# A change to a kernel

A Trainium2 kernel in Tile. Each change is traced through the code before it is run; then its result is given, and at the end why.

## The inputs

From the reference program:

~~~python
D_MODEL = 1024
BATCH = 1
SEQ = 1024
DEPTH = 2
N_EVEN = (DEPTH + 1) // 2
N_ODD = DEPTH // 2
HG_HEADS = 4
HG_DK = 128
HG_DV = 128
HG_WIDTH = HG_HEADS * HG_DK
HG_CHUNK = 32
CV_CH = D_MODEL - HG_HEADS * HG_DV
CV_K = 31
IN_COLS = 4 * HG_WIDTH + 2 * CV_CH
POOL_WINDOWS = (2, 4, 8, 16)
POOL_GROUPS = len(POOL_WINDOWS)
POOL_CH = D_MODEL // POOL_GROUPS
MEM_LEN = 256
XA_HEADS = 4
XA_DH = D_MODEL // XA_HEADS
D_FF = -(-(8 * D_MODEL) // (3 * 256)) * 256
ALPHA = (2 * DEPTH) ** 0.25
BETA = (8 * DEPTH) ** -0.25
LN_EPS = 1e-5
RMS_EPS = 1e-6
kernel_name = "hgrn2_conformer_pool_hybrid_deepnorm"
_drawn_inputs = setup_inputs
def setup_inputs(seed: int = 0) -> dict:
    key = jax.random.key(seed)
    ks = jax.random.split(key, 32)
    f32 = jnp.float32
    nrm = lambda k, shape, scale: jax.random.normal(k, shape, f32) * scale
    gain = lambda k, shape: 1.0 + 0.02 * jax.random.normal(k, shape, f32)
    bias = lambda k, shape: 0.02 * jax.random.normal(k, shape, f32)
    d = D_MODEL
    return {
        "x": jax.random.normal(ks[0], (BATCH, SEQ, d), f32),
        "mem": jax.random.normal(ks[1], (BATCH, MEM_LEN, d), f32),
        "lb_param": nrm(ks[2], (DEPTH + 1, HG_WIDTH), 0.1),
        "mem_ln_g": gain(ks[3], (d,)),
        "mem_ln_b": bias(ks[4], (d,)),
        "ab_w_in": nrm(ks[5], (N_EVEN, d, IN_COLS), d ** -0.5),
        "hg_norm_g": gain(ks[6], (N_EVEN, HG_HEADS * HG_DV)),
        "cv_w": nrm(ks[7], (N_EVEN, CV_K, 1, CV_CH), CV_K ** -0.5),
        "cv_b": bias(ks[8], (N_EVEN, CV_CH)),
        "cv_ln_g": gain(ks[9], (N_EVEN, CV_CH)),
        "cv_ln_b": bias(ks[10], (N_EVEN, CV_CH)),
        "ab_w_out": nrm(ks[11], (N_EVEN, d, d), BETA * d ** -0.5),
        "pool_w": nrm(ks[12], (N_ODD, POOL_GROUPS, POOL_CH, POOL_CH), BETA * POOL_CH ** -0.5),
        "pool_scale": gain(ks[13], (N_ODD, d)),
        "ln_mix_g": gain(ks[14], (DEPTH, d)),
        "ln_mix_b": bias(ks[15], (DEPTH, d)),
        "xa_wq": nrm(ks[16], (DEPTH, d, d), d ** -0.5),
        "xa_wk": nrm(ks[17], (DEPTH, d, d), d ** -0.5),
        "xa_wv": nrm(ks[18], (DEPTH, d, d), d ** -0.5),
        "xa_wo": nrm(ks[19], (DEPTH, d, d), BETA * d ** -0.5),
        "ln_xa_g": gain(ks[20], (DEPTH, d)),
        "ln_xa_b": bias(ks[21], (DEPTH, d)),
        "ffn_wg": nrm(ks[22], (DEPTH, d, D_FF), d ** -0.5),
        "ffn_wu": nrm(ks[23], (DEPTH, d, D_FF), d ** -0.5),
        "ffn_wd": nrm(ks[24], (DEPTH, D_FF, d), BETA * D_FF ** -0.5),
        "ln_ffn_g": gain(ks[25], (DEPTH, d)),
        "ln_ffn_b": bias(ks[26], (DEPTH, d)),
    }
def setup_inputs(seed=0):
    import zlib
    import numpy as np
    out = dict(_drawn_inputs(seed))
    spreads = {}
    factors = {'lb_param': 6.198,
     'mem_ln_g': 8.0,
     'mem_ln_b': 5.569,
     'hg_norm_g': 8.0,
     'cv_b': 8.0,
     'cv_ln_g': 8.0,
     'cv_ln_b': 8.0,
     'pool_scale': 8.0}
    for name, (base, spread) in spreads.items():
        noise = np.random.default_rng([zlib.crc32(name.encode()), seed]).standard_normal(out[name].shape)
        drawn = base * np.exp(spread * noise) if base else spread * noise
        out[name] = __import__('jax').numpy.asarray(drawn.astype(out[name].dtype))
    for name, factor in factors.items():
        out[name] = (out[name] * factor).astype(out[name].dtype)
    return out
~~~

## The kernel

This version passes the check below. Parts that the changes do not touch are left out, as marked.

~~~python
from contextlib import ExitStack
import concourse.bass as bass
import concourse.tile as tile
from concourse import mybir
from concourse._compat import with_exitstack
F32 = mybir.dt.float32
F32R = mybir.dt.float32r
BF16 = mybir.dt.bfloat16
U32 = mybir.dt.uint32
AF = mybir.ActivationFunctionType
ALU = mybir.AluOpType
AX = mybir.AxisListType
P = 128
S = 1024
D = 1024
DC = D // P
NT = S // P
FF = 2816
NFF = FF // P
HF = NFF // 2
MEM = 256
HEADS = 4
CH = 32
CVK = 31
DEPTH = 2
ALPHA = (2 * DEPTH) ** 0.25
LN_EPS = 1e-5
RMS_EPS = 1e-6
SM_SCALE = (D // HEADS) ** -0.5
POOL_WINDOWS = (2, 4, 8, 16)
ORDER_A = (1, 2, 5, 6, 3, 7, 4)
ORDER_D = (1, 5, 6, 3, 7, 4, 2)
ORDER_P = (1, 2, 6, 5, 7, 3, 4)
CHAIN = {1: 1, 6: 1, 7: 1, 4: 1, 5: 5, 3: 5, 2: 2}
ENDS = (4, 3, 2)
DOWN_A = {1: 0, 2: 1, 4: 2, 5: 3, 6: 4, 7: 5, 3: 6}
DOWN_B = {1: (0, 0), 5: (0, 1), 6: (1, 1), 4: (1, 0)}
AFFINE = {(1, 2): ((0, "vector"), (4, "gpsimd")), (1, 3): ((1, "vector"),), (1, 4): ((2, "vector"), (5, "gpsimd")),
          (1, 5): ((3, "vector"),), (5, 1): ((6, "gpsimd"),), (5, 3): ((7, "vector"),)}
C_LB = 0
C_HG = C_LB + 12
C_CVW = C_HG + 4
C_CVB = C_CVW + 4 * CVK
C_CLG = C_CVB + 4
C_CLB = C_CLG + 4
C_XG = C_CLB + 4
C_XB = C_XG + 8 * DEPTH
C_END = C_XB + 8 * DEPTH
K_ID = 0
K_CAUSAL = K_ID + P
K_CHUNK = K_CAUSAL + P
K_PREV = K_CHUNK + 4
K_BAND = K_PREV + 4 * 16
K_END = K_BAND + 4 * 2 * P
class Weights:
    def __init__(self, k):
        self.k = k
        self.items = []
        self.pos = self.loaded = self.split = 0
        self.split_ahead = 1
        self.lo_engine = ("vector",)
    def add(self, src, shape, scale=None, raw=False, page=False):
        self.items.append(dict(src=src, shape=shape, scale=scale, keep=raw or page, page=page))
    def load(self, parts=None):
        k, it = self.k, self.items[self.loaded]
        if it["page"]:
            it["raw"] = k.page(f"wp{self.loaded}", it["shape"])
        else:
            it["raw"] = k.raw.tile([P] + it["shape"], F32, tag="raw", name=f"raw{self.loaded}")
        if parts is None:
            k.nc.sync.dma_start(it["raw"], it["src"])
        else:
            for c in parts:
                k.nc.sync.dma_start(it["raw"][:, c, :], it["src"][:, c, :])
        self.loaded += 1
        return it["raw"]
    def parts(self):
        k, it, n = self.k, self.items[self.split], self.split
        it.pop("raw")
        it["hi"] = k.page(f"wh{n}", it["shape"], F32R)
        it["lo"] = k.page(f"wl{n}", it["shape"], F32R)
        self.split += 1
        return it["hi"], it["lo"]
    def split_next(self):
        k, it, n = self.k, self.items[self.split], self.split
        if it["keep"]:
            self.split += 1
            return
        raw = it.pop("raw")
        if it["scale"] is not None:
            r4 = raw.rearrange("p (g u) c -> p g u c", u=2)
            k.nc.vector.tensor_tensor(r4, r4, it["scale"](), op=ALU.mult)
        hi = k.page(f"wh{n}", it["shape"], F32R)
        lo = k.page(f"wl{n}", it["shape"], F32R)
        k.nc.scalar.copy(hi, raw)
        eng = getattr(k.nc, self.lo_engine[n % len(self.lo_engine)])
        eng.tensor_tensor(lo, raw, hi.bitcast(F32), op=ALU.subtract)
        it["hi"], it["lo"] = hi, lo
        self.split += 1
    def ahead(self, n_split, n_dma):
        while self.split < min(len(self.items), self.pos + n_split):
            if self.loaded <= self.split:
                self.load()
            self.split_next()
        while self.loaded < min(len(self.items), self.pos + n_dma):
            self.load()
    def take(self):
        self.ahead(1, 1)
        it = self.items[self.pos]
        self.pos += 1
        self.ahead(self.split_ahead, self.split_ahead + 3)
        return it.pop("raw") if it["keep"] else (it.pop("hi"), it.pop("lo"))
class Kern:
    def __init__(self, ctx, tc, a):
        self.tc, self.nc, self.a = tc, tc.nc, a
        nc = self.nc
        self.pool = ctx.enter_context(tc.tile_pool(name="pages", bufs=a["n_pages"]))
        self.raw = ctx.enter_context(tc.tile_pool(name="rawp", bufs=4))
        dram = ctx.enter_context(tc.tile_pool(name="dram", bufs=1, space=bass.MemoryType.DRAM))
        self.xD = [dram.tile([P, D], F32, name=f"xD{t}") for t in range(NT)]
        self.hD = [dram.tile([7, P, min(2, HF - c), 512], F32, name=f"hD{c}") for c in range(0, HF, 2)]
        self.memT = [dram.tile([P, 4, MEM], F32, name=f"memT{q}") for q in range(2)]
        self.tmp = ctx.enter_context(tc.tile_pool(name="tmp", bufs=4))
        self.small = ctx.enter_context(tc.tile_pool(name="small", bufs=16))
        self.cst = ctx.enter_context(tc.tile_pool(name="cst", bufs=1))
        self.psum = ctx.enter_context(tc.tile_pool(name="psum", bufs=8, space=bass.MemoryType.PSUM))
        self.n = 0
        self.w = Weights(self)
        self.bg = []
        self.bg2 = []
        self.bg3 = []
        self.credit = [0.0, 0.0]
        self.later = []
        self.AT = [None, None]
    def page(self, name, shape, dt=F32):
        self.n += 1
        return self.pool.tile([P] + shape, dt, tag="pg", name=f"{name}_{self.n}")
    def t2(self, name, shape, dt=F32, tag="t2", bufs=4):
        self.n += 1
        return self.tmp.tile([P] + shape, dt, tag=tag, bufs=bufs, name=f"{name}_{self.n}")
    def sm(self, name, n):
        self.n += 1
        return self.small.tile([P, n], F32, tag="sm", name=f"{name}_{self.n}")
    def ps(self, name, shape=(512,)):
        self.n += 1
        return self.psum.tile([P] + list(shape), F32, tag="ps", name=f"{name}_{self.n}")
    @staticmethod
    def _step(q, n):
        while q and n > 0:
            try:
                next(q[0])
                n -= 1
            except StopIteration:
                q.pop(0)
    def pump(self, n=1, n2=1):
        self._step(self.bg3, 1)
        for i, (q, c) in enumerate(((self.bg, n), (self.bg2, n2))):
            self.credit[i] += c
            k = int(self.credit[i])
            self.credit[i] -= k
            self._step(q, k)
    def drain(self):
        while self.bg or self.bg2:
            self.pump()
    def mm3(self, out, lh, ll, rh, rl, start, stop, more=False):
        mm = self.nc.tensor.matmul
        mm(out, ll, rh, start=start, stop=False, skip_group_check=more)
        mm(out, lh, rl, start=False, stop=False, skip_group_check=more)
        mm(out, lh, rh, start=False, stop=stop, skip_group_check=more)
    def split(self, hi, lo, src, lo_engine="vector"):
        self.nc.scalar.copy(hi, src)
        getattr(self.nc, lo_engine).tensor_tensor(lo, src, hi.bitcast(F32), op=ALU.subtract)
    def ln_params(self, g, b, n=D):
        nc = self.nc
        gt, bt = self.page("lng", [n]), self.page("lnb", [n])
        nc.sync.dma_start(gt, g.unsqueeze(0).broadcast_to([P, n]))
        nc.sync.dma_start(bt, b.unsqueeze(0).broadcast_to([P, n]))
        return gt, bt
    def rstd(self, out, var, eps):
        nc = self.nc
        nc.gpsimd.tensor_scalar(out, var, 1.0, eps, op0=ALU.mult, op1=ALU.add)
        nc.gpsimd.tensor_tensor(out, out, self.mhalf, op=ALU.pow)
    def ln_stats(self, parts, eps=LN_EPS):
        nc = self.nc
        st = self.sm("st", 6 * len(parts))
        mv = self.sm("mv", 3)
        for i, p in enumerate(parts):
            nc.vector.bn_stats(st[:, 6 * i:6 * i + 6], p)
        nc.vector.bn_aggr(mv[:, 0:2], st.rearrange("p (a b) -> p a b", b=6))
        self.rstd(mv[:, 2:3], mv[:, 1:2], eps)
        return mv
    def add_res(self, x, ps, eh, first=True, acc=None):
        sl = x[:, eh * 512:eh * 512 + 512]
        acc = None if acc is None else acc[:, eh:eh + 1]
        if first or acc is not None:
            self.nc.vector.scalar_tensor_tensor(sl, sl, ALPHA if first else 1.0, ps, op0=ALU.mult, op1=ALU.add, accum_out=acc)
        else:
            self.nc.vector.tensor_tensor(sl, sl, ps, op=ALU.add)
    def ln_a(self, x, st):
        nc = self.nc
        nc.vector.tensor_scalar(st[:, 2:3], st[:, 0:1], st[:, 1:2], -1.0 / D, op0=ALU.add, op1=ALU.mult)
        nc.scalar.activation(self.sq, x, AF.Square, bias=st[:, 2:3], accum_out=st[:, 3:4])
        nc.gpsimd.tensor_scalar(st[:, 3:4], st[:, 3:4], 1.0 / D, LN_EPS, op0=ALU.mult, op1=ALU.add)
        nc.gpsimd.tensor_tensor(st[:, 4:5], st[:, 3:4], self.mhalf, op=ALU.pow)
    def ln_b(self, x, st, gb):
        nc = self.nc
        nc.vector.scalar_tensor_tensor(x, x, st[:, 2:3], gb[0], op0=ALU.add, op1=ALU.mult)
        nc.vector.scalar_tensor_tensor(x, x, st[:, 4:5], gb[1], op0=ALU.mult, op1=ALU.add)
    def ln_n(self, x, st):
        nc = self.nc
        nc.gpsimd.tensor_tensor(st[:, 5:6], st[:, 2:3], st[:, 4:5], op=ALU.mult)
        nc.scalar.activation(x, x, AF.Identity, bias=st[:, 5:6], scale=st[:, 4:5])
    def transpose(self, out, x):
        self.nc.tensor.transpose(out, x, self.ident)
    def consts(self):
        nc, a = self.nc, self.a
        self.par = self.cst.tile([P, C_END], F32, name="par")
        nc.sync.dma_start(self.par, a["par"])
        self.kc = self.cst.tile([P, K_BAND], F32, name="kc")
        nc.sync.dma_start(self.kc, a["consts"][:, 0:K_BAND])
        self.ident = self.kc[:, K_ID:K_ID + P]
        self.causal = self.kc[:, K_CAUSAL:K_CAUSAL + P].bitcast(U32)
        self.prev = self.kc[:, K_PREV:K_PREV + 64].rearrange("p (a b) -> p a b", b=16)
        self.chmask = self.kc[:, K_CHUNK:K_CHUNK + 4]
        self.mhalf_t = self.cst.tile([P, 1], F32, name="mhalf_t")
        nc.gpsimd.memset(self.mhalf_t, -0.5)
        self.mhalf = self.mhalf_t[:, 0:1]
        self.sq = self.cst.tile([P, D], BF16, name="sq")
    def lower_bound(self):
        nc = self.nc
        lbp = self.par[:, C_LB:C_LB + 12]
        lbt = self.cst.tile([P, 32], F32, name="lbt")
# ... lines 233 to 236 left out
        for r in range(3):
            nc.vector.tensor_tensor(e[:, 4 * r:4 * r + 4], lbp[:, 4 * r:4 * r + 4], m, op=ALU.subtract)
        nc.scalar.activation(e, e, AF.Exp)
        nc.vector.tensor_tensor(s, e[:, 0:4], e[:, 4:8], op=ALU.add)
# ... lines 241 to 244 left out
    def load_xT(self):
        self.XH, self.XL = [[], []], [[], []]
        w = self.w
        dma = self.nc.sync.dma_start
        raws = [[self.page("xraw", [2, 512]) for _ in range(4)] for _ in range(2)]
        cuts = (slice(0, 1), slice(1, 2), slice(2, DC))
        r0 = w.load(cuts[:1])
        dma(raws[0][0][:, 0, :], self.a["xT"][0, 0, :, 0, :])
        for c in cuts[1:]:
            dma(r0[:, c, :], w.items[0]["src"][:, c, :])
        dma(raws[0][0][:, 1, :], self.a["xT"][0, 0, :, 1, :])
        for dp in range(1, 4):
# ... lines 257 to 261 left out
        for h in range(2):
            for dp, raw in enumerate(raws[h]):
                hi, lo = self.page("xh", [2, 512], F32R), self.page("xl", [2, 512], F32R)
                if h == 0 and dp == 0:
                    wh, wl = w.parts()
                    self.split(wh[:, cuts[0], :], wl[:, cuts[0], :], r0[:, cuts[0], :])
                    self.split(hi[:, 0, :], lo[:, 0, :], raw[:, 0, :])
                    for c in cuts[1:]:
                        self.split(wh[:, c, :], wl[:, c, :], r0[:, c, :])
                    self.split(hi[:, 1, :], lo[:, 1, :], raw[:, 1, :])
                else:
                    self.split(hi, lo, raw)
                self.XH[h].append(hi)
                self.XL[h].append(lo)
            if h == 0:
                w.split_next()
    def xT_of(self, h, kc):
        return self.XH[h][kc // 2][:, kc % 2, :], self.XL[h][kc // 2][:, kc % 2, :]
    def proj(self, banks, halves=(0, 1), pump=(1.3, 0.6), w=None, ahead=False):
        wh, wl = w or self.w.take()
        for kc in range(DC):
            for h in halves:
                xh, xl = self.xT_of(h, kc)
                self.mm3(banks[h], wh[:, kc, :], wl[:, kc, :], xh, xl, kc == 0, kc == DC - 1)
            self.pump(*pump)
            if ahead and kc in (2, 5):
                self.w.ahead(2 + (kc == 5), 4)
    def conv_taps(self, g, u):
        nc = self.nc
        acc = self.cacc[g] = self.page("cacc", [S])
        w = self.par[:, C_CVW + g * CVK:C_CVW + (g + 1) * CVK]
        nc.vector.tensor_scalar(acc, u, w[:, CVK - 1:CVK], self.par[:, C_CVB + g:C_CVB + g + 1],
                                op0=ALU.mult, op1=ALU.add)
        yield
        for s in range(1, CVK):
            j = CVK - 1 - s
            nc.vector.scalar_tensor_tensor(acc[:, s:], u[:, :S - s], w[:, j:j + 1], acc[:, s:],
                                           op0=ALU.mult, op1=ALU.add)
            yield
    def y_page(self, i, k, c):
        if (i, k, c // 2) not in self.Y:
            self.Y[i, k, c // 2] = self.page("y", [2, 512])
        return self.Y[i, k, c // 2][:, c % 2, :]
    def conv_norm(self):
        nc = self.nc
        live = {}
        for t in range(NT + 2):
            if t < NT:
# ... lines 310 to 314 left out
                yield
                nc.vector.tensor_scalar(live[t], pt, mv[:, 0:1], mv[:, 2:3], op0=ALU.subtract, op1=ALU.mult)
            yield
            if t >= 2:
                un = live.pop(t - 2)
                pb = self.ps("cvb", (4, P))
                for g in range(4):
# ... lines 322 to 348 left out
        nc.scalar.activation(kt, b, AF.Exp, scale=-1.0)
# ... lines 350 to 358 left out
    def hgrn_core(self, h, qt, kt, ke, dec, vf, sg):
# ... lines 360 to 362 left out
        live = {}
# ... lines 364 to 377 left out
        def stage_b(t):
            vk, vm, sc = live[t]
            pd = self.ps("hgd")
            nc.tensor.matmul(pd, vk[:, P:2 * P], vm.rearrange("p a b -> p (a b)"), start=True, stop=True)
            for c in range(4):
                n = 4 * t + c
                if n == S // CH - 1:
                    break
                new = self.ssp.tile([P, P], F32, tag="st", name=f"state{h}_{n}")
                nc.vector.scalar_tensor_tensor(new, sst[n], dec[:, n:n + 1], pd[:, c * P:(c + 1) * P],
                                               op0=ALU.mult, op1=ALU.add)
                sst.append(new)
# ... lines 390 to 403 left out
        def stage_d(t):
            on, po, ss = live[(t, "o")]
            nc.scalar.activation(on, po[:, 0:P], AF.Copy, scale=ss[:, 1:2])
        def stage_e(t):
            on = live.pop((t, "o"))[0]
            i, j = divmod(t, 4)
            if j == 0:
                oT[i] = self.ps("hgt")
            self.transpose(oT[i][:, j * P:(j + 1) * P], on)
            if j == 3:
                sl = slice(i * 512, i * 512 + 512)
                nc.vector.scalar_tensor_tensor(self.y_page(i, 0, h), oT[i], self.par[:, C_HG + h:C_HG + h + 1], sg[:, sl],
                                               op0=ALU.mult, op1=ALU.mult)
                self.y_ready[i] += 1
# ... lines 418 to 432 left out
    def mixer0(self):
# ... lines 434 to 437 left out
        self.ssp = self.ctx0.enter_context(self.tc.tile_pool(name="ssp", bufs=10))
        self.smb = []
        for i in range(3):
            self.smb.append(self.ssp.tile([P, P], F32, tag=f"sc{i}", bufs=1, name=f"sc{i}"))
            nc.gpsimd.memset(self.smb[i], 0.0)
        self.szero = self.ssp.tile([P, P], F32, tag="sz", bufs=1, name="szero")
        nc.gpsimd.memset(self.szero, 0.0)
        self.rmask = self.ssp.tile([P, S], BF16, tag="rm", bufs=1, name="rmask")
# ... lines 446 to 493 left out
    def out_operands(self):
        A, B = {}, {}
        for k in (1, 2):
            B[k] = [self.w.take() for _ in range(2)]
        while self.y_ready[0] < 4:
            self.pump()
        A[1] = [self.Y[0, 0, g] for g in range(2)]
        self.sides = A, B
        self.src = self.operands7(ORDER_A, lambda j, g: A[j][g], lambda j, g: B[j][g], 2)
        self.made = [next(self.src) for _ in range(2)]
    def mixer0_out(self):
# ... lines 505 to 508 left out
        A, B = self.sides
        take2 = lambda: [self.w.take() for _ in range(2)]
        Y = lambda i, k: [self.Y[i, k, g] for g in range(2)]
        def load(t):
            x[t] = self.page("x", [D])
            nc.sync.dma_start(x[t], self.a["x"][t * P:(t + 1) * P, :])
        def add(j, p, b):
            self.add_block(j, b, x[p], x[p + 4], sts[p], sts[p + 4])
            if j == 3:
                self.ln_a(x[p], sts[p])
            if j == 4:
                self.w.ahead(4 + (p + 1) // 2, 7)
                self.ln_a(x[p + 4], sts[p + 4])
                if p > 1:
                    self.ln_b(x[p + 2], sts[p + 2], gb)
        def hook(j, g):
            if j == 1:
                if g == 0:
# ... lines 527 to 557 left out
        self.last = [lambda t=t: self.ln_b(x[t], sts[t], gb) for t in (6, 7)]
# ... lines 559 to 574 left out
        for _ in range(14):
# ... lines 576 to 587 left out
    def mem_load(self):
        self.M = [self.w.take() for _ in range(2)]
# ... lines 590 to 602 left out
    def mem_k(self):
        self.KH, self.KL = [], []
        self.mem_load()
        yield from self.mem_proj(self.KH, self.KL)
    def mem_v(self, load):
        self.VH, self.VL = [], []
        if load:
            self.mem_load()
        yield from self.mem_proj(self.VH, self.VL)
        self.M = None
# ... lines 613 to 633 left out
    def combos_B(self, B, step, eng):
# ... lines 635 to 647 left out
        else:
            for g in range(2):
                tt(B[2][g], B[2][g], B[6][g], op=ALU.subtract)
            B[4] = B[2]
    def down_B(self, eng):
        tt, take = eng.tensor_tensor, self.w.take
        T, T3, B22, B21 = {}, {}, {}, {}
        def get(j, g):
            if j == 1:
                r = T[g] = take()
            elif j == 5:
                T3[g], r = take(), T[g]
                tt(r, T3[g], r, op=ALU.subtract)
            elif j == 7:
                r = T3.pop(g)
                tt(r, B22.pop(g), r, op=ALU.subtract)
            elif j == 6:
                B22[g], r = take(), T[g]
                tt(r, B22[g], r, op=ALU.subtract)
            elif j == 4:
                B21[g], r = take(), T.pop(g)
                tt(r, B21[g], r, op=ALU.subtract)
            elif j == 3:
                r = B22[g]
            else:
                r = B21.pop(g)
            return r
        return get
    def operands7(self, order, fa, fb, ng, fast=()):
        for j in order:
            for g in range(ng):
                r = []
                for f, eng in ((fa, "vector" if (j, g) in fast else "gpsimd"), (fb, "vector")):
                    src = f(j, g)
                    hi, lo = self.page("dh", list(src.shape[1:]), F32R), self.page("dl", list(src.shape[1:]), F32R)
                    self.split(hi, lo, src, eng)
                    r += [hi, lo]
                yield r
    def seven(self, order, made, src, ng, nc, look, add, hook, outer):
        left = 7 * ng
        def mm(bank, o, p, g, j):
            tk = slice(p * P, (p + 1) * P)
            for i in range(o[0].shape[1]):
                c = 2 * g + i
                self.mm3(bank, o[0][:, i, tk], o[1][:, i, tk], o[2][:, i, :], o[3][:, i, :], c == 0 and j == CHAIN[j], c == nc - 1,
                         j != CHAIN[j])
        chains = {}
        for j in order:
            hold = []
            for g in range(ng):
                hook(j, g)
                if g == 0:
                    if j == CHAIN[j]:
                        chains[j] = [self.ps(f"D{j}") for _ in range(4)]
                    banks = chains[CHAIN[j]]
                while len(made) < min(look(j), left):
                    made.append(next(src))
                o = made.pop(0)
                left -= 1
                if j == order[-1] and g >= outer:
                    hold.append((g, o))
                    continue
                for p in range(4):
                    mm(banks[p], o, p, g, j)
                    self.pump()
            for p in range(4):
                for g, o in hold:
                    mm(banks[p], o, p, g, j)
                add(j, p, banks[p])
                if j in ENDS:
                    banks[p] = None
    def add_block(self, j, b, x0, x1, s0, s1):
        x, st, eh, first = {1: (x0, None, 0, True), 2: (x0, s0, 0, False), 6: (x0, None, 1, True), 3: (x0, s0, 1, False),
                            5: (x1, None, 1, True), 7: (x1, s1, 1, False), 4: (x1, s1, 0, True)}[j]
        self.add_res(x, b, eh, first=first, acc=st)
    def blocks_T(self, tiles, layer=None, on_vector=(1, 3, 5, 7)):
# ... lines 724 to 739 left out
    def spill(self, ts):
        for t in ts:
            self.nc.scalar.dma_start(self.xD[t], self.x[t])
    def scores_T(self, h):
        f = self.blocks_T(self.x[4 * h:4 * h + 4])
        self.AT[h] = (f[:2], f[2:])
    def build_A(self):
        nc = self.nc
        KH, KL = self.KH, self.KL
        self.w.split_ahead = 2
        self.w.lo_engine = ("vector",)
        A, B = {}, {}
# ... lines 752 to 789 left out
    def softmax(self, p, pool):
# ... lines 791 to 793 left out
        nc.vector.tensor_scalar(nb, mx, -SM_SCALE, 0.0, op0=ALU.mult, op1=ALU.add)
        yield True
        for h in range(HEADS):
            nc.scalar.activation(p[:, h, :], p[:, h, :], AF.Exp, bias=nb[:, h:h + 1], scale=SM_SCALE, accum_out=sm[:, h:h + 1])
        yield True
        nc.vector.reciprocal(rs, sm)
        if pool:
            nc.gpsimd.tensor_tensor(p, p, rs.unsqueeze(2).broadcast_to([P, HEADS, MEM]), op=ALU.mult)
            return
        for h in range(HEADS):
            nc.vector.tensor_scalar(p[:, h, :], p[:, h, :], rs[:, h:h + 1], None, op0=ALU.mult)
    def softmaxes(self, ts):
        live = []
        todo = [self.softmax(self.Pm[t], t in (1, 2, 3, 4, 5, 6, 7)) for t in ts]
        while todo or live:
            if todo:
                live.append(todo.pop(0))
            for g in reversed(live[:]):
                if next(g, None) is None:
                    live.remove(g)
            yield
    def attn_scores(self):
# ... lines 816 to 818 left out
        A, B = self.sides
        first = self.softmaxes(range(4))
        def half(t, eh):
            if Pm[t] is None:
                Pm[t] = self.page("p", [HEADS, MEM])
            return Pm[t][:, 2 * eh:2 * eh + 2, :].rearrange("p a b -> p (a b)")
        def add(j, p, b):
            q, eh = {1: (p, 0), 2: (p, 0), 6: (p, 1), 3: (p, 1), 5: (p + 4, 1), 7: (p + 4, 1), 4: (p + 4, 0)}[j]
            if j in (2, 3, 7):
                tt(half(q, eh), b, half(q, eh), op=ALU.add)
            else:
                nc.scalar.copy(half(q, eh), b)
        def hook(j, g):
            if j == 6 and g == 0:
                self.combos_B(B, 3, nc.vector)
                self.combos_A(A, 3, nc.gpsimd)
            if j in (7, 4):
                next(first)
            if j == 4 and g == 1:
                self.w.ahead(4, 6)
        self.seven(ORDER_A, self.made, self.src, 2, 4, lambda j: 4 if j in (3, 7) else 3, add, hook, 2)
        next(first)
        self.first = first
    def build_VWo(self):
        nc = self.nc
        VH, VL = self.VH, self.VL
        self.w.split_ahead = 2
        A, B = {}, {}
# ... lines 847 to 850 left out
        for h in range(HEADS):
            if h == 3:
                self.w.split_ahead = 1
            if h % 2 == 0:
                for k in ((1, "12"), (2, 3))[h // 2]:
                    B[k] = [self.page("B", [2, 512]) for _ in range(2)]
            wo = [self.w.take() for _ in range(2)]
            for mc in range(2):
                if h == 0 and mc == 0:
                    next(self.first)
                next(rest, None)
                for n in range(2):
# ... lines 863 to 872 left out
                    else:
                        nc.scalar.copy(b, pv)
                if h == 1 and mc == 0:
                    f = self.blocks_T(view[:4])
                    A.update({1: f[:2], 2: f[2:]})
            if h == 2:
                self.src = self.operands7(ORDER_A, lambda j, g: A[j][g], lambda j, g: B[j][g], 2)
            if h >= 2:
                self.made.append(next(self.src))
            if h >= 2:
                for t in (0, 1) if h == 2 else (2, 3):
                    self.x[t] = self.page("x", [D])
                    nc.sync.dma_start(self.x[t], self.xD[t])
        self.made.append(next(self.src))
        self.combos_B(B, 0, nc.vector)
        f = self.blocks_T(view[4:])
# ... lines 889 to 891 left out
    def attn_out(self, layer):
        nc = self.nc
        x = self.x
        A, B = self.sides
        sts = [self.sm("lst", 6) for _ in range(NT)]
        self.w.lo_engine = ("gpsimd",)
        def add(j, p, b):
            if j == 4 and p == 0:
                self.ffn_first_half(layer)
            self.add_block(j, b, x[p], x[p + 4], sts[p], sts[p + 4])
            if j == 3:
                self.ln_a(x[p], sts[p])
            if j == 4:
                self.ln_a(x[p + 4], sts[p + 4])
                if p:
                    self.ln_n(x[p + 3], sts[p + 3])
        def hook(j, g):
            if j == 1:
                if g == 0:
# ... lines 911 to 916 left out
            if (j, g) in ((2, 1), (5, 0)):
                for t in (4 + 2 * (j == 5), 5 + 2 * (j == 5)):
                    x[t] = self.page("x", [D])
                    nc.sync.dma_start(x[t], self.xD[t])
            if j == 6 and g == 0:
                self.combos_B(B, 3, nc.vector)
# ... lines 923 to 928 left out
            if j == 4:
                self.spill((2 * g, 2 * g + 1))
        self.seven(ORDER_A, self.made, self.src, 2, 4, lambda j: 4 if j in (3, 7) else 3, add, hook, 0)
        self.ln_n(x[-1], sts[-1])
    def block(self, pages):
        r = []
        for p in pages:
            hi, lo = self.page("xh", [2, 512], F32R), self.page("xl", [2, 512], F32R)
            self.split(hi, lo, p)
            r += [(hi[:, j, :], lo[:, j, :]) for j in range(2)]
        return r
    def ffn_first_half(self, layer):
        self.XF = self.blocks_T(self.x[:4], layer, (5, 7))
        self.XB = {1: self.block(self.XF[:2]), 2: self.block(self.XF[2:])}
    def ffn(self, layer):
        nc = self.nc
        tt = nc.vector.tensor_tensor
        X = self.XB
        f0, self.XF = self.XF, None
        def operand(src, lo_engine="vector"):
            pg = self.page("op", [2, 4, P], F32R)
            nc.scalar.copy(pg[:, 0], src)
            getattr(nc, lo_engine).tensor_tensor(pg[:, 1], src, pg[:, 0].bitcast(F32), op=ALU.subtract)
            return [(pg[:, 0, k, :], pg[:, 1, k, :]) for k in range(4)]
        def operands(order, lo_engine="vector"):
            r0, r1 = self.w.take(), self.w.take()
            a11, a12, a21, a22 = r0[:, :4], r0[:, 4:], r1[:, :4], r1[:, 4:]
            s = self.page("s", [2, 4, P])
            s1, s2 = s[:, 0], s[:, 1]
            eng = getattr(nc, lo_engine).tensor_tensor
            done = set()
            def need(n):
                if n in done:
                    return
                done.add(n)
                if n == 1:
                    eng(s1, a21, a22, op=ALU.add)
                elif n == 2:
                    need(1)
                    eng(s2, s1, a11, op=ALU.subtract)
                elif n == 3:
                    need(1)
                    eng(a21, a11, a21, op=ALU.subtract)
                else:
                    need(2)
                    eng(a12, a12, s2, op=ALU.subtract)
            src = {1: a11, 2: a12, 3: a12, 4: a22, 5: s1, 6: s2, 7: a21}
            for j in order:
                if j in (3, 5, 6, 7):
                    need({3: 4, 5: 1, 6: 2, 7: 3}[j])
                yield operand(src[j], lo_engine)
        def product(bank, w, x, first):
            for k in range(4):
                self.mm3(bank, w[k][0], w[k][1], x[k][0], x[k][1], k == 0 and first, k == 3, not first)
        later = self.later
        def store(c, h):
            a11, a21, a12, a22 = h[0][:, 0, :], h[0][:, 1, :], h[1][:, 0, :], h[1][:, 1, :]
            s12, s34 = self.page("s12", [2, 512]), self.page("s34", [2, 512])
            s1, s2, s3, s4 = s12[:, 0, :], s12[:, 1, :], s34[:, 0, :], s34[:, 1, :]
            gp = nc.gpsimd.tensor_tensor
            gp(s1, a21, a22, op=ALU.add)
            gp(s3, a11, a21, op=ALU.subtract)
            gp(s2, s1, a11, op=ALU.subtract)
            gp(s4, a12, s2, op=ALU.subtract)
            dst = self.hD[c // 2][:, :, c % 2, :]
            def put(lo, src):
                return lambda: nc.scalar.dma_start(dst[lo:lo + src.shape[1]].rearrange("s p n -> p s n"), src)
            later.extend([(0, put(0, h[0][:, 0:1, :])), (0, put(1, h[1])), (3, put(3, s12)), (4, put(5, s34))])
        def finish(m, st, i, j, add, bank):
            g = st["g"][i][:, j, :]
            if m % 2 == 0:
                if add is None:
                    nc.scalar.activation(g, bank, AF.Silu)
                else:
                    tt(g, bank, add, op=ALU.add)
                    nc.scalar.activation(g, g, AF.Silu)
            else:
                h = st["h"][i][:, j, :]
                if add is None:
                    tt(h, bank, g, op=ALU.mult)
                else:
                    tt(h, bank, add, op=ALU.add)
                    tt(h, h, g, op=ALU.mult)
                st["n"] += 1
                if st["n"] == 4:
                    store(m // 2, st["h"])
        pair = {}
        def state(m):
            if m % 2 == 0:
                pair["g"] = [self.page("sg", [2, 512]) for _ in range(2)]
                return dict(g=pair["g"])
            return dict(g=pair["g"], h=[self.page("hf", [2, 512]) for _ in range(2)], n=0)
        self.w.split_ahead = 1
        self.w.lo_engine = ("vector",)
        w4 = [self.w.take() for _ in range(2)]
        st = [state(0)]
        st.append(state(1))
        def plain(i, m, j, mid=None):
            b = self.ps("pl")
            w = w4[2 * i + m]
            for kc in range(DC):
                x = (X[1] if kc < 4 else X[2]) if j == 0 else (X[0] if kc < 4 else X[3])
                self.mm3(b, w[0][:, kc, :], w[1][:, kc, :], x[kc % 4][0], x[kc % 4][1], kc == 0, kc == DC - 1)
                if kc == 4 and mid is not None:
                    mid()
            self.emit_later()
            finish(m, st[m], i, j, None, b)
        f1 = []
        plain(0, 0, 0)
        plain(0, 1, 0)
        w4 += [self.w.take() for _ in range(2)]
        self.spill(range(4, NT))
        plain(1, 0, 0, lambda: f1.extend(self.blocks_T(self.x[4:], layer)))
        X[0] = self.block(f1[:2])
        X[3] = self.block(f1[2:])
        plain(1, 1, 0)
        for i in range(2):
            tt(f0[i], f1[i], f0[i], op=ALU.subtract)
        X[5] = self.block(f0[:2])
        plain(0, 0, 1)
        for i in range(2):
            tt(f0[i], f1[2 + i], f0[i], op=ALU.subtract)
        X[6] = self.block(f0[:2])
        plain(0, 1, 1)
        for i in range(2):
            tt(f1[i], f1[2 + i], f1[i], op=ALU.subtract)
        X[7] = self.block(f1[:2])
        plain(1, 0, 1)
        self.w.split_ahead = 0
        order = ORDER_P
        def all_ops():
            for m in range(2, NFF):
                yield from operands(order)
        src = all_ops()
        made = [next(src) for _ in range(3)]
        for i in range(2):
            tt(f0[2 + i], f0[2 + i], f0[i], op=ALU.subtract)
        X[4] = self.block(f0[2:])
        plain(1, 1, 1)
        X.pop(0)
        f0 = f1 = w4 = None
        stream = [(m, j) for m in range(2, NFF) for j in order]
        self.down_ops = self.down_operands()
        self.down_made = []
        banks, u = {}, {}
        for n, (m, j) in enumerate(stream):
            left = len(stream) - n
            while len(made) < min(4, left):
                made.append(next(src))
            if j == 1:
                st = state(m)
            w = made.pop(0)
            if j == CHAIN[j]:
                banks[j] = self.ps(f"P{j}")
            b = banks[CHAIN[j]]
            product(b, w, X[j], j == CHAIN[j])
            if left <= 7:
                X[j] = None
            if left in (3, 1):
                self.down_made.append(next(self.down_ops))
            self.emit_later()
            if j in (1, 6, 5):
                u[j] = self.t2("u", [512])
                nc.scalar.copy(u[j], b)
            elif j == 2:
                finish(m, st, 0, 0, u.pop(1), b)
            elif j == 7:
                finish(m, st, 1, 1, u.pop(5), b)
            elif j == 3:
                finish(m, st, 0, 1, u.pop(6), b)
            else:
                finish(m, st, 1, 0, None, b)
            if j in ENDS:
                banks.pop(CHAIN[j])
            b = None
        self.XB = X = w = None
        pair.clear()
        st = None
        self.ffn_down(layer)
    def emit_later(self):
        run = [f for n, f in self.later if n <= 0]
        self.later[:] = [(n - 1, f) for n, f in self.later if n > 0]
        for f in run:
            f()
    def down_operands(self):
        return self.operands7(ORDER_D, lambda j, g: self.w.take(), self.down_B(self.nc.vector), len(self.hD))
    def ffn_down(self, layer):
        nc = self.nc
        self.w.split_ahead = 0
        self.w.lo_engine = ("gpsimd",)
        x = self.x = [None] * NT
        sts = [self.sm("lst", 5) for _ in range(NT)]
        gb, gx = [], []
        def norm_b(t):
            self.ln_b(x[t], sts[t], gb)
            if layer == DEPTH - 1:
                nc.sync.dma_start(self.a["out"][t * P:(t + 1) * P, :], x[t])
        def add(j, p, b):
            if j == 2 and p:
                norm_b(p - 1)
            self.add_block(j, b, x[p], x[p + 4], sts[p], sts[p + 4])
            if j == 4:
                self.ln_a(x[p + 4], sts[p + 4])
            if j == 2:
                self.ln_a(x[p], sts[p])
                if layer < DEPTH - 1 and p < 2:
                    self.w.ahead(2 * p + 2, 2 * p + 4)
        def hook(j, g):
            self.emit_later()
            if j == 1 and g < 4:
                for t in (g, g + 4):
                    x[t] = self.page("x", [D])
                    nc.sync.dma_start(x[t], self.xD[t])
            if j == 1 and g == 0:
                gx.extend(self.ln_params(self.a["ln_xa_g"][layer], self.a["ln_xa_b"][layer]))
            for t, eng in AFFINE.get((j, g), ()):
                eng = getattr(nc, eng)
                eng.tensor_tensor(x[t], x[t], gx[0], op=ALU.mult)
                eng.tensor_tensor(x[t], x[t], gx[1], op=ALU.add)
            if j == 4 and g == 0:
                gb.extend(self.ln_params(self.a["ln_ffn_g"][layer], self.a["ln_ffn_b"][layer]))
            if j == 2 and 1 <= g < 5:
                norm_b(3 + g)
        self.seven(ORDER_D, self.down_made, self.down_ops, len(self.hD), HF, lambda j: 6 if j in (4, 2) else 4, add, hook, 1)
        self.down_ops = self.down_made = None
        self.last = (x[3], sts[3], gb)
        if layer == DEPTH - 1:
            x, st = x[3], sts[3]
            nc.vector.scalar_tensor_tensor(x, x, st[:, 2:3], gb[0], op0=ALU.add, op1=ALU.mult)
            for i, q in enumerate((nc.scalar, nc.sync)):
                sl = slice(i * 512, i * 512 + 512)
                nc.vector.scalar_tensor_tensor(x[:, sl], x[:, sl], st[:, 4:5], gb[1][:, sl], op0=ALU.mult, op1=ALU.add)
                q.dma_start(self.a["out"][3 * P:4 * P, sl], x[:, sl])
    def mixer1(self):
        nc = self.nc
        pscale = self.pscale = self.page("pscale", [D])
        nc.sync.dma_start(pscale, self.a["pool_scale"].broadcast_to([P, D]))
        self.band = []
        for i in range(2):
            self.band.append(self.page("band", [4, P]))
            nc.sync.dma_start(self.band[i], self.a["consts"][:, K_BAND + i * 512:K_BAND + (i + 1) * 512].rearrange(
                "p (a b) -> p a b", b=P))
        self.w.split_ahead = 2
        for n, _ in enumerate(self.mem_k()):
            if n == 8:
                self.ln_b(*self.last)
        filler = self.mem_v(False)
        gb = self.ln_params(self.a["ln_mix_g"][1], self.a["ln_mix_b"][1])
        pw = [self.w.take() for _ in range(2)]
        def window(t):
            ph, pl = self.page("ph", [8, P], F32R), self.page("pl", [8, P], F32R)
            for q in range(2):
                pt = self.ps("pp", (4, P))
                for j in range(4):
                    c = 4 * q + j
                    g = c // 2
                    cs = slice(c * P, (c + 1) * P)
                    nc.tensor.matmul(pt[:, j, :], self.x[t][:, cs], self.band[0 if t == 0 else 1][:, g, :], start=True, stop=t == 0)
                    if t > 0:
                        nc.tensor.matmul(pt[:, j, 0:16], self.xlast[:, cs], self.prev[:, g, :], start=False, stop=True)
                self.split(ph[:, 4 * q:4 * q + 4, :], pl[:, 4 * q:4 * q + 4, :], pt)
            return ph, pl
        nxt = window(0)
        for t in range(NT):
# ... lines 1193 to 1198 left out
                po = self.ps("py")
# ... lines 1200 to 1215 left out
        self.ln_b(self.x[-1], prev, gb)
    def plan(self):
        a, w = self.a, self.w
        def mem_k(l, extra=None, at=8):
            for q in range(2):
                w.add(self.memT[q], [4, MEM])
            for i in range(8):
                if i == at:
                    extra()
                w.add(a["wk"][l, i], [8, P])
        def wout(eh):
            for kp in range(4):
                w.add(a["w_out"][eh, kp], [2, 512], page=True)
        def mem_v(l):
            for i in range(8):
                w.add(a["wv"][l, i], [8, P])
        def attn(l):
            for i in range(8):
                w.add(a["wqT"][l, i], [8, P])
            for i in range(8):
                w.add(a["xa_wo"][l, i * P:(i + 1) * P, :], [D])
        def ffn(l):
            for c in range(2):
                w.add(a["wg"][l, HF * c], [8, P])
                w.add(a["wu"][l, HF * c], [8, P])
            for m in range(2, NFF):
                for r in range(2):
                    w.add(a["wg" if m % 2 == 0 else "wu"][l, m // 2 + HF * r], [8, P], raw=True)
            for j in ORDER_D:
                for g, h in enumerate(self.hD):
                    w.add(h[DOWN_A[j]], [min(2, HF - 2 * g), 512], raw=True)
                    if j in DOWN_B:
                        r, c = DOWN_B[j]
                        w.add(a["wd"][l, r, c, :, 2 * g:min(2 * g + 2, HF), :], [min(2, HF - 2 * g), 512], page=True)
        for i in range(24):
            w.add(a["w_in"][i], [8, P])
        mem_k(0, lambda: wout(0), 7)
        wout(1)
        for q in range(2):
            w.add(self.memT[q], [4, MEM])
        mem_v(0)
        attn(0)
        ffn(0)
        mem_k(1)
        for i in range(2):
            w.add(a["pool_w"][i], [4, 256], (lambda i: lambda: self.pscale[:, i * 512:(i + 1) * 512].rearrange(
                "p (g c) -> p g c", c=256).unsqueeze(2).broadcast_to([P, 2, 2, 256]))(i))
        mem_v(1)
        attn(1)
        ffn(1)
    def build(self):
        a = self.a
        stop = a.get("stop", 99)
        self.plan()
        with ExitStack() as c0:
            self.ctx0 = c0
            self.mixer0()
            self._step(self.bg2, 1000)
            self.bg2.append(self.conv_norm())
            for n, _ in enumerate(self.mem_k()):
                if n == 0:
# ... lines 1277 to 1280 left out
            self.mixer0_out()
        for n, _ in enumerate(self.mem_v(True)):
            if n in (2, 4, 6):
                self.spill((n - 2, n - 1))
            if n in (10, 16):
                self.last.pop(0)()
            if n == 20:
                self.scores_T(0)
# ... lines 1289 to 1291 left out
        for l in range(DEPTH):
# ... lines 1293 to 1302 left out
            self.dump(4, self.x)
    def dump(self, i, tiles, lo=None):
        if "dbg" in self.a:
            for j, t in enumerate(tiles):
                s = t.rearrange("p a b -> p (a b)") if len(t.shape) == 3 else t
                if lo is not None:
                    q = self.page("dbg", [D])
                    self.nc.vector.tensor_tensor(q, t.bitcast(F32), lo[j].bitcast(F32), op=ALU.add)
                    s = q
                self.nc.sync.dma_start(self.a["dbg"][i, j], s)
@with_exitstack
def trunk_kernel(ctx: ExitStack, tc: tile.TileContext, **a):
    a.setdefault("n_pages", 44)
    ctx.enter_context(tc.manual_schedule())
    Kern(ctx, tc, a).build()
def layout(inp):
    import numpy as np
    f = {k: np.asarray(v) for k, v in inp.items()}
    def cols(w):
        l, d, n = w.shape
        return w.reshape(l, d // P, P, n // P, P).transpose(0, 3, 2, 1, 4)
    def ch(v, r):
        return v.reshape(r, 4, P).transpose(2, 0, 1).reshape(P, r * 4)
    order = []
    for g in range(4):
# ... lines 1328 to 1336 left out
    same = (i[:, None] // CH == i[None, :] // CH) & (i[:, None] <= i[None, :])
# ... lines 1338 to 1346 left out
    wq = f["xa_wq"].reshape(DEPTH, 8, P, 8, P).transpose(0, 1, 4, 3, 2)
    out = dict(
        x=f["x"][0],
        xT=f["x"][0].reshape(2, 512, 4, 2, P).transpose(0, 2, 4, 3, 1),
# ... lines 1351 to 1354 left out
        pool_scale=f["pool_scale"], wqT=wq, wk=cols(f["xa_wk"]), wv=cols(f["xa_wv"]), xa_wo=f["xa_wo"],
        wg=cols(f["ffn_wg"]), wu=cols(f["ffn_wu"]), wd=f["ffn_wd"].reshape(DEPTH, 2, HF, P, 2, 512).transpose(0, 1, 4, 3, 2, 5),
        ln_mix_g=f["ln_mix_g"], ln_mix_b=f["ln_mix_b"], ln_xa_g=f["ln_xa_g"], ln_xa_b=f["ln_xa_b"],
        ln_ffn_g=f["ln_ffn_g"], ln_ffn_b=f["ln_ffn_b"],
    )
    return {k: np.ascontiguousarray(v) for k, v in out.items()}
def kernel(**inputs):
    import concourse.bacc as bacc
    from concourse.bass_utils import run_bass_kernel_spmd
    nc = bacc.Bacc("TRN2", target_bir_lowering=False, num_devices=1, dynamic_dma_scratch_size=1024)
    arrays = layout(inputs)
    aps = {k: nc.dram_tensor(f"in_{k}", v.shape, mybir.dt.from_np(v.dtype), kind="ExternalInput").ap() for k, v in arrays.items()}
    aps["out"] = nc.dram_tensor("out_x", (S, D), F32, kind="ExternalOutput").ap()
    with tile.TileContext(nc) as tc:
        trunk_kernel(tc, **aps)
    r = run_bass_kernel_spmd(nc, [{f"in_{k}": v for k, v in arrays.items()}], core_ids=[0])
    return r.results[0]["out_x"].reshape(1, S, D)
~~~

## The check

Each version is built for the chip and then run in the instruction-level simulator with its race detector on. The run must end, and the outputs must be finite and agree with the reference within bounds. A version can fail by a data race, a semaphore race, a deadlock, NaN or inf, wrong values, a read of memory that it has not written, or a refusal by the build. The simulator fills memory that was never written with NaN and refuses most reads of bytes that still belong to an earlier tile. Tile gives a tile its slot at its first write; tiles of one tag take their slots in the order in which the code first writes them, while other ready work may be reordered; a deadlock over slots is found when the kernel is built. The race detector takes semaphore waits and drains, with what follows from them, as order. Queue order serves between TensorE's matmuls and transposes, except in the row-tile case below; on another engine it does not order a compute instruction's write after an earlier compute instruction's read, whatever the distance. It also counts as data races, when nothing orders them, two engines on one PSUM bank and 32-partition quadrant, reads included; two matmuls from different row tiles of one tiling mode into one bank and quadrant; and two Pool instructions in which different Q7 cores both read or both write the same 16 partitions, the cores being counted from each operand's start partition. A wait on an engine's compute instruction covers its earlier compute instructions. Most reads of SBUF or PSUM bytes last written under another tensor's name are refused, padding included.

## Change 1, to the kernel above

~~~diff
--- before.py
+++ after.py
@@ -59,16 +59,16 @@
         self.pos = self.loaded = self.split = 0
         self.split_ahead = 1
         self.lo_engine = ("vector",)
-    def add(self, src, shape, scale=None, raw=False, page=False):
-        self.items.append(dict(src=src, shape=shape, scale=scale, keep=raw or page, page=page))
+    def add(self, src, shape, scale=None, raw=False, page=False, dt=F32):
+        self.items.append(dict(src=src, shape=shape, scale=scale, keep=raw or page, page=page, dt=dt))
     def load(self, parts=None):
         k, it = self.k, self.items[self.loaded]
         if it["page"]:
-            it["raw"] = k.page(f"wp{self.loaded}", it["shape"])
+            it["raw"] = k.page(f"wp{self.loaded}", it["shape"], it["dt"])
         else:
-            it["raw"] = k.raw.tile([P] + it["shape"], F32, tag="raw", name=f"raw{self.loaded}")
+            it["raw"] = k.raw.tile([P] + it["shape"], it["dt"], tag="raw", name=f"raw{self.loaded}")
         if parts is None:
-            k.nc.sync.dma_start(it["raw"], it["src"])
+            k.nc.sync.dma_start(it["raw"].bitcast(F32), it["src"])
         else:
             for c in parts:
                 k.nc.sync.dma_start(it["raw"][:, c, :], it["src"][:, c, :])
@@ -118,7 +118,7 @@
         self.raw = ctx.enter_context(tc.tile_pool(name="rawp", bufs=4))
         dram = ctx.enter_context(tc.tile_pool(name="dram", bufs=1, space=bass.MemoryType.DRAM))
         self.xD = [dram.tile([P, D], F32, name=f"xD{t}") for t in range(NT)]
-        self.hD = [dram.tile([7, P, min(2, HF - c), 512], F32, name=f"hD{c}") for c in range(0, HF, 2)]
+        self.hD = [dram.tile([2, 7, P, min(2, HF - c), 512], F32, name=f"hD{c}") for c in range(0, HF, 2)]
         self.memT = [dram.tile([P, 4, MEM], F32, name=f"memT{q}") for q in range(2)]
         self.tmp = ctx.enter_context(tc.tile_pool(name="tmp", bufs=4))
         self.small = ctx.enter_context(tc.tile_pool(name="small", bufs=16))
@@ -986,14 +986,32 @@
             s12, s34 = self.page("s12", [2, 512]), self.page("s34", [2, 512])
             s1, s2, s3, s4 = s12[:, 0, :], s12[:, 1, :], s34[:, 0, :], s34[:, 1, :]
             gp = nc.gpsimd.tensor_tensor
+            dst = self.hD[c // 2][:, :, :, c % 2, :]
+            last = c == HF - 1
+            part = {}
+            def split(k, src):
+                part[k] = self.page("sh", [2, 512], F32R)
+                nc.scalar.copy(part[k], src)
+                gp(src.bitcast(F32R), src, part[k].bitcast(F32), op=ALU.subtract)
+            def split11():
+                nc.scalar.copy(a21.bitcast(F32R), a11)
+                gp(a11.bitcast(F32R), a11, a21, op=ALU.subtract)
+            def put(to, src):
+                nc.scalar.dma_start(to.rearrange("s p n -> p s n"), src.bitcast(F32))
+            def put2(k, lo, src):
+                put(dst[1, lo:lo + 2], part.pop(k))
+                later.append((2, lambda: put(dst[0, lo:lo + 2], src)))
             gp(s1, a21, a22, op=ALU.add)
             gp(s3, a11, a21, op=ALU.subtract)
             gp(s2, s1, a11, op=ALU.subtract)
+            if last:
+                split11()
             gp(s4, a12, s2, op=ALU.subtract)
-            dst = self.hD[c // 2][:, :, c % 2, :]
-            def put(lo, src):
-                return lambda: nc.scalar.dma_start(dst[lo:lo + src.shape[1]].rearrange("s p n -> p s n"), src)
-            later.extend([(0, put(0, h[0][:, 0:1, :])), (0, put(1, h[1])), (3, put(3, s12)), (4, put(5, s34))])
+            n = (0, 1, 1, 1, 1, 2, 2) if last else (0, 1, 1, 2, 3, 3, 4)
+            for at, f in zip(n, (lambda: split(1, h[1]), lambda: put2(1, 1, h[1]),
+                                 lambda: (last or split11(), later.append((0 if last else 3, lambda: put(dst[:, 0], h[0])))),
+                                 lambda: split(3, s12), lambda: split(5, s34), lambda: put2(3, 3, s12), lambda: put2(5, 5, s34))):
+                later.append((at, f))
         def finish(m, st, i, j, add, bank):
             g = st["g"][i][:, j, :]
             if m % 2 == 0:
@@ -1111,7 +1129,14 @@
         for f in run:
             f()
     def down_operands(self):
-        return self.operands7(ORDER_D, lambda j, g: self.w.take(), self.down_B(self.nc.vector), len(self.hD))
+        fb = self.down_B(self.nc.vector)
+        for j in ORDER_D:
+            for g in range(len(self.hD)):
+                r = [self.w.take() for _ in range(2)]
+                src = fb(j, g)
+                r += [self.page("dh", list(src.shape[1:]), F32R), self.page("dl", list(src.shape[1:]), F32R)]
+                self.split(r[2], r[3], src)
+                yield r
     def ffn_down(self, layer):
         nc = self.nc
         self.w.split_ahead = 0
@@ -1149,7 +1174,7 @@
                 gb.extend(self.ln_params(self.a["ln_ffn_g"][layer], self.a["ln_ffn_b"][layer]))
             if j == 2 and 1 <= g < 5:
                 norm_b(3 + g)
-        self.seven(ORDER_D, self.down_made, self.down_ops, len(self.hD), HF, lambda j: 6 if j in (4, 2) else 4, add, hook, 1)
+        self.seven(ORDER_D, self.down_made, self.down_ops, len(self.hD), HF, lambda j: 4, add, hook, 1)
         self.down_ops = self.down_made = None
         self.last = (x[3], sts[3], gb)
         if layer == DEPTH - 1:
@@ -1243,7 +1268,8 @@
                     w.add(a["wg" if m % 2 == 0 else "wu"][l, m // 2 + HF * r], [8, P], raw=True)
             for j in ORDER_D:
                 for g, h in enumerate(self.hD):
-                    w.add(h[DOWN_A[j]], [min(2, HF - 2 * g), 512], raw=True)
+                    for page in (False, True):
+                        w.add(h[int(not page), DOWN_A[j]], [min(2, HF - 2 * g), 512], raw=True, page=page, dt=F32R)
                     if j in DOWN_B:
                         r, c = DOWN_B[j]
                         w.add(a["wd"][l, r, c, :, 2 * g:min(2 * g + 2, HF), :], [min(2, HF - 2 * g), 512], page=True)
~~~

### Trace

**Step 1. Hunks, in order.**
- `Weights.add` / `load`: items gain `dt`. Tiles of tags "raw" (pool `rawp`) and "pg" may be F32R, and the DMA writes them through `.bitcast(F32)`.
- `hD`: shape becomes `[2, 7, P, min(2, HF - c), 512]`, giving a high and a low plane.
- `store`: the h operands are split into high and low parts (in place, plus "sh" pages) and put to DRAM at new delays in `later`.
- `down_operands`: the A side is two `take()` calls. Only the B side is still split into "dh"/"dl" pages.
- `seven` call: `look` is 4 everywhere, where it was 6 for j in (4, 2).
- `plan`: two A items per (j, g). `page=False` goes to `rawp` and `page=True` to the page pool, both F32R.

**Step 2. Do planes and slots agree between writer and reader?**
`put2` writes `dst[1, lo:lo+2]` from `part` (high) and `dst[0, lo:lo+2]` from `src` (low). `split11` puts the high part of a11 in a21 and the low part in a11. `put(dst[:, 0], h[0])` therefore sends index 0 = low and index 1 = high.

The plan reads `h[int(not page), ...]`: first page False, plane 1, high; then page True, plane 0, low. The operand is `[hi, lo, hi, lo]`, which `mm` indexes as o[0]..o[3]. Slots 0; 1,2; 3,4; 5,6 hold a11; a12,a22; s1,s2; s3,s4, as before. Consistent.

**Step 3. Is a value overwritten before its last reader?**
`split11` overwrites a21, whose readers s1 and s3 are issued earlier in `store`. It then overwrites a11, read by s3 and s2, also earlier. `split(1, h[1])` overwrites a12, and its reader s4 is issued inside `store`, before any `later` entry runs. Tile tracks those write-after-read dependencies, so the values are right.

**Step 4. Operand legality.**
GpSimd and ScalarE operands here are SBUF pages, and no PSUM reaches GpSimd. The DMA sees F32 on both sides, so it does not cast; the Trainium skill's DMA page says a float32r destination would cast, and casting needs the GpSimd queue. The stored bits came from F32R writes. Whether the builder demands a rounding producer right before an F32R matmul is not shown, so nothing rests on it.

**Step 5. Take order against plan order.**
For j=1 the plan per g is high, low, wd. `down_operands` takes two and then `fb(1, g)` does `T[g] = take()`. For j=5 `T3[g]` takes, for j=6 `B22[g]`, for j=4 `B21[g]`. For j=3, 7, 2 no B take occurs, and DOWN_B has only 1, 5, 6, 4. The sequences match.

**Step 6. Are c ≤ 9 puts issued before their loads?**
The stream has 140 entries. m=19 (c=9) ends at n=125. Its `later` entries run from n=126, and the final appended put (from `put2(5, 5, s34)` at n=130, delay 2) runs at n=133. Down loads reach hD[4] only in `seven`. Those are ordered.

**Step 7. And c=10, the last?**
`store(10, ...)` runs at n=139, after that trip's `emit_later`. The next call is `hook(1, 0)`.
- Call 1 (g=0): `split(1, h[1])`.
- Call 2 (g=1): `put2(1, 1, h[1])`, then the third lambda, which only appends `(0, put(dst[:, 0], h[0]))`. `run` was already formed, so this put waits for call 3.
- Call 3 (g=2): the a11 put.

Loads, with down items counted from 0 and three per g at j=1: operands g=0 and g=1 are made at n=137 and n=139, so pos=6 and loaded=9. At g=0 in `seven`, `made` grows from 2 to 4, so pos=12 and loaded=15. At g=1 one more operand (g=4) is made: its first take gives pos=13, and `ahead(0, 3)` loads item 15, which is `hD[5][1, 0]`. The next take loads item 16, `hD[5][0, 0]`.

Both loads are issued after call 2 and before call 3 issues the put that writes those bytes. In layer 0 nothing has written them. This is a read of unwritten DRAM in program order, visible when the simulator runs.

**Step 8. How long do the raw slots live now?**
Before, an A item in `rawp` was read by the split and released. Now the `rawp` tile itself is o[0], read by matmuls. The pool has `bufs=4` and everything there shares `tag="raw"`.

Ordinary j: `made` holds at most 4 operands, so 4 raw tiles. A prefetched fifth waits until the popped operand's four `mm` calls end. Those matmuls need nothing later, so progress is made.

Last j: ORDER_D ends with j=2, and the call passes `outer=1`. With ng=6, `if j == order[-1] and g >= outer: hold.append((g, o)); continue` collects g=1, 2, 3, 4, 5: five operands, each with its own raw tile as o[0]. Only g=0 is multiplied in the g loop.

**Step 9. Does holding five of them block?**
The held matmuls run as `for p in range(4): for g, o in hold: mm(...)`. In trip p=0 the order is g=1, 2, 3, 4, 5. The last reader of g=1's raw tile is in trip p=3.

Raw tiles get slots in order. Once g=0's tile and all earlier ones are released, g=1..4 occupy all four slots. g=5's raw tile (item `[1, 512]`, same tag) needs a slot for its DMA, and the first to free is g=1's, after p=3. PE reaches p=0, g=5 before p=3, and matmuls start in program order.

The cycle is: the p=0, g=5 matmul waits for its load; the load waits for g=1's slot; that slot waits for a matmul behind the blocked one.

Does a smaller `look` help? `look` bounds `made` only. The popped operands sit in `hold` and still own their slots.

Could g=5's high part come from the page pool instead? Page False goes to `k.raw.tile(...)`, and the page=True item is the low one. No release intervenes, so the cycle holds on every schedule.

**Step 10. Remaining places.**
The low operands are pages, as the "dh"/"dl" A pair was, so page demand per operand does not rise there. Extra "sh" pages live for only a few trips; the page total cannot be formed from the printed lines. `add`, AFFINE and the PSUM chains are untouched. `part.pop(k)` follows `split(k, ...)` in every delay: 0 then 1, 2 then 3, 3 then 4, and for the last c 1 then 2.

**Step 11. Weighing.**
Two faults stand. The early load of `hD[5]` slot 0 reads unwritten DRAM, but only when the program runs. The raw-slot cycle at j=2 (five held tiles, four slots) is certain and is met when slots are assigned, since a deadlock over slots is found while the kernel is built. The forecast is that the build stops on that deadlock, ahead of any simulated read.

Verdict before the run: it deadlocks (chance of passing: 3 in 100).

### Result

The version deadlocked.

~~~text
DeadlockException: Deadlock detected!
Tile raw218_10789 (needed by I-10790, InstDMACopy from kernel.py::71) is waiting for a slot of tag 'raw' of pool 'rawp' (bufs=4); all of that tag's slots are held by raw210_10648, raw212_10681, raw214_10713, raw216_10745.
If the tiles on a line above must be live at the same time, raise bufs= for their tag or give some of them another tag.
  line 1394, in kernel: with tile.TileContext(nc) as tc:
~~~

## Trying a fix

Steps 8 and 9 found it: `raw218` is the high part for j=2, g=5, while `raw210` to `raw216` are g=1 to g=4, held because `outer` is 1, against `bufs=4` of `rawp`. One operand fewer must be held. Step 7's early load of `hD[5]` slot 0 also needs its put moved before it.

~~~diff
--- before.py
+++ after.py
@@ -1010,5 +1010,5 @@
             n = (0, 1, 1, 1, 1, 2, 2) if last else (0, 1, 1, 2, 3, 3, 4)
             for at, f in zip(n, (lambda: split(1, h[1]), lambda: put2(1, 1, h[1]),
-                                 lambda: (last or split11(), later.append((0 if last else 3, lambda: put(dst[:, 0], h[0])))),
+                                 lambda: put(dst[:, 0], h[0]) if last else (split11(), later.append((3, lambda: put(dst[:, 0], h[0])))),
                                  lambda: split(3, s12), lambda: split(5, s34), lambda: put2(3, 3, s12), lambda: put2(5, 5, s34))):
                 later.append((at, f))
@@ -1175,5 +1175,5 @@
             if j == 2 and 1 <= g < 5:
                 norm_b(3 + g)
-        self.seven(ORDER_D, self.down_made, self.down_ops, len(self.hD), HF, lambda j: 4, add, hook, 1)
+        self.seven(ORDER_D, self.down_made, self.down_ops, len(self.hD), HF, lambda j: 4, add, hook, 2)
         self.down_ops = self.down_made = None
         self.last = (x[3], sts[3], gb)
~~~

With `outer` 2, g=0 and g=1 are multiplied in the g loop and only g=2 to g=5 are held: four raw tiles for four slots. The last a11 put now runs in `hook(1, 1)`, ahead of the takes that load `hD[5]`. The next layer's `memT` load waits for a held tile, but no remaining matmul needs it. Page pressure, or a race hidden so far, could still fail the run; a pass is more likely. Chance of passing: 77 in 100.

The patched version passed the check.

The pass confirms that four held high parts fit the four slots and that the build finishes; it was not run on a chip. The patch cures both faults by moving work, with no wait added. It keeps the direct loads and gives up one operand of the hold, so g=1 no longer takes part in the second pass. Holding one operand fewer is what four slots ask for, but it is not the only cure: the message also names a larger `bufs` or another tag. No run tested the moved a11 put alone, so its need rests on Step 7's count. No other printed place needs mending.

## Why change 1 failed

A tile of a full tag can be written only when an earlier one is free, so no matmul that waits for its load may stand, on TensorE, before the last reader of every tile that holds a slot. The rule comes from the slot count, the hold loop and the message. In the earlier passing kernel the hold loop was the same, but `operands7` split each raw tile into "dh" and "dl" pages, and the slot was free after the split.

The second fault has its own rule: a put queued in `later` must be issued before the load that reads its bytes. Before the change the a11 put had delay 0 and ran at call 1; the change moved it to call 3, behind those loads.

On a chip. The build stops while the instructions are being ordered, so no program exists and nothing reaches a chip.

The trace in hindsight. The forecast was right. Step 9 decided it, and its count of held tiles agrees with the message. Steps 2, 3, 5, 6, 8 and 9 hold on a recount. Step 7's second fault also recounts: the loads of items 15 and 16 are issued at j=1, g=1, while the a11 put comes at the third `emit_later`. It was never seen in a run, since the build stopped first, and the patched version does not have it: its put is issued at call 2, ahead of those loads. Step 4 left open whether F32R loads may feed matmuls directly; the later pass settles that for the checker, for these loads from `hD`.

To carry over. When a change lets matmuls read a prefetched tile directly instead of a split copy, count the tiles of its tag alive in the loop that holds operands for a second pass, and compare that count with `bufs`.
